# A change to a kernel

A Trainium2 kernel in raw Bass. Each change is traced through the code before it is run; then its result is given, and at the end why.

## The inputs

From the reference program:

~~~python
D_MODEL = 1024
BATCH = 1
SEQ = 512
DEPTH = 2
HEAD_DIM = 64
N_HEADS_A = 8
N_HEADS_B = 8
N_HEADS_C = 8
WIDTH_A = N_HEADS_A * HEAD_DIM
WIDTH_B = N_HEADS_B * HEAD_DIM
WIDTH_C = N_HEADS_C * HEAD_DIM
WIDTH_D = D_MODEL // 2
POOL_WINDOWS = (2, 4, 8, 16)
N_POOL_GROUPS = len(POOL_WINDOWS)
POOL_GROUP_DIM = WIDTH_D // N_POOL_GROUPS
CHUNK = 128
Q_BLOCK = 128
PLE_DIM = 256
N_EXPERT_GROUPS = 4
EXPERTS_PER_GROUP = 4
N_EXPERTS = N_EXPERT_GROUPS * EXPERTS_PER_GROUP
TOP_K_INNER = 2
D_EXPERT = 256
RMS_EPS = 1e-6
N_EVEN = (DEPTH + 1) // 2
N_ODD = DEPTH // 2
EVEN_IN = 2 * WIDTH_A + 3 * WIDTH_B
ODD_IN = 3 * WIDTH_C + N_HEADS_C + WIDTH_D
kernel_name = "hybrid_sgu_stickbreak_fox_pool_hmoe"
_drawn_inputs = setup_inputs
def setup_inputs(seed: int = 0) -> dict:
    key = jax.random.key(seed)
    ks = iter(jax.random.split(key, 32))
    nrm = lambda shape, scale: jax.random.normal(next(ks), shape, jnp.float32) * scale
    gain = lambda shape: 1.0 + 0.02 * jax.random.normal(next(ks), shape, jnp.float32)
    return {
        "x": nrm((BATCH, SEQ, D_MODEL), 1.0),
        "p": nrm((DEPTH, BATCH, SEQ, PLE_DIM), 1.0),
        "norm_mix": gain((DEPTH, D_MODEL)),
        "norm_ffn": gain((DEPTH, D_MODEL)),
        "even_w_in": nrm((N_EVEN, D_MODEL, EVEN_IN), D_MODEL ** -0.5),
        "sgu_w": nrm((N_EVEN, N_HEADS_A, CHUNK, CHUNK), CHUNK ** -0.5),
        "sgu_b": gain((N_EVEN, N_HEADS_A, CHUNK)),
        "sgu_norm": gain((N_EVEN, N_HEADS_A, HEAD_DIM)),
        "even_w_out": nrm((N_EVEN, WIDTH_A + WIDTH_B, D_MODEL), (WIDTH_A + WIDTH_B) ** -0.5),
        "odd_w_in": nrm((N_ODD, D_MODEL, ODD_IN), D_MODEL ** -0.5),
        "forget_bias": jax.random.uniform(next(ks), (N_ODD, N_HEADS_C), jnp.float32, 1.0, 4.0),
        "q_norm": gain((N_ODD, HEAD_DIM)),
        "k_norm": gain((N_ODD, HEAD_DIM)),
        "pool_w": nrm((N_ODD, N_POOL_GROUPS, POOL_GROUP_DIM, POOL_GROUP_DIM), POOL_GROUP_DIM ** -0.5),
        "pool_scale": 1.0 + 0.1 * jax.random.normal(next(ks), (N_ODD, WIDTH_D), jnp.float32),
        "odd_w_out": nrm((N_ODD, WIDTH_C + WIDTH_D, D_MODEL), (WIDTH_C + WIDTH_D) ** -0.5),
        "router_group_w": nrm((DEPTH, D_MODEL, N_EXPERT_GROUPS), D_MODEL ** -0.5),
        "router_group_b": nrm((DEPTH, N_EXPERT_GROUPS), 0.01),
        "router_expert_w": nrm((DEPTH, D_MODEL, N_EXPERTS), D_MODEL ** -0.5),
        "router_expert_b": nrm((DEPTH, N_EXPERTS), 0.01),
        "expert_w_gate": nrm((DEPTH, N_EXPERTS, D_MODEL, D_EXPERT), D_MODEL ** -0.5),
        "expert_w_up": nrm((DEPTH, N_EXPERTS, D_MODEL, D_EXPERT), D_MODEL ** -0.5),
        "expert_w_down": nrm((DEPTH, N_EXPERTS, D_EXPERT, D_MODEL), D_EXPERT ** -0.5),
        "ple_w_proj": nrm((DEPTH, PLE_DIM, D_MODEL), PLE_DIM ** -0.5),
        "ple_norm": gain((DEPTH, D_MODEL)),
        "ple_w_gate": nrm((DEPTH, D_MODEL, D_MODEL), D_MODEL ** -0.5),
    }
def setup_inputs(seed=0):
    import zlib
    import numpy as np
    out = dict(_drawn_inputs(seed))
    spreads = {}
    factors = {'sgu_b': 2.971,
     'sgu_norm': 4.409,
     'q_norm': 8.0,
     'k_norm': 8.0,
     'router_group_b': 22.626,
     'router_expert_b': 9.736,
     'ple_norm': 3.772,
     'norm_ffn': 3.391,
     'pool_scale': 3.436}
    for name, (base, spread) in spreads.items():
        noise = np.random.default_rng([zlib.crc32(name.encode()), seed]).standard_normal(out[name].shape)
        drawn = base * np.exp(spread * noise) if base else spread * noise
        out[name] = __import__('jax').numpy.asarray(drawn.astype(out[name].dtype))
    for name, factor in factors.items():
        out[name] = (out[name] * factor).astype(out[name].dtype)
    return out
~~~

## The kernel

This version passes the check below. Parts that the changes do not touch are left out, as marked.

~~~python
from contextlib import ExitStack
import numpy as np
import concourse.bass as bass
from concourse import mybir
F32 = mybir.dt.float32
F32R = mybir.dt.float32r
BF16 = mybir.dt.bfloat16
I32 = mybir.dt.int32
ALU = mybir.AluOpType
ACT = mybir.ActivationFunctionType
AX = mybir.AxisListType.X
P = 128
D = 1024
S = 512
MT = S // P
KD = D // P
HD = 64
NH = 8
W = NH * HD
DEPTH = 2
PLE = 256
KP = PLE // P
NE = 16
NG = 4
EG = NE // NG
DE = 256
OV = 7
OVT = OV + OV % 2
TILES = NE + OVT
EPS = 1e-6
SCALE = HD ** -0.5
NEG = -1e30
WINDOWS = (2, 4, 8, 16)
BW = P + 16
SMALL = 48
def constants():
    i = np.arange(P)
    ident = np.eye(P, dtype=np.float32)
    strict = np.where(i[None, :] >= i[:, None], NEG, 0.0)
    causal = np.where(i[None, :] > i[:, None], NEG, 0.0)
    before = (i[:, None] < i[None, :]).astype(np.float32)
# ... lines 42 to 62 left out
def trunk(nc, a, out):
    ctx = ExitStack()
    with ctx:
        def sb(name, shape, dt=F32):
            return ctx.enter_context(nc.sbuf_tensor(name, shape, dt))
        def sem(name):
            return ctx.enter_context(nc.semaphore(name))
        def sems(name, n=DEPTH):
            return [sem(f"{name}{i}") for i in range(n)]
        bank = [ctx.enter_context(nc.psum_tensor(f"bank{i}", [P, 512], F32)) for i in range(8)]
        h = sb("h", [P, MT, D])
        def at_(name, offset, shape, dt=F32):
            return nc.alloc_sbuf_tensor_at(name, shape, dt, offset=arena + offset)
        arena = nc.sbuf_base
        sb("arena", [P, 16 * 1024])
        KB = 1024
        xT = at_("xT", 0, [P, KD, S])
        xh = at_("xh", 0, [P, KD, S], F32R)
# ... lines 81 to 84 left out
        xl = at_("xl", 16 * KB, [P, KD, S], F32R)
        wh = at_("wh", 32 * KB, [P, 4, 2, 512], F32R)
        wl = at_("wl", 48 * KB, [P, 4, 2, 512], F32R)
# ... lines 88 to 135 left out
        ident, upto, ones, tril = (cf[:, i, :] for i in range(4))
        identb, strictb, causalb, beforeb, onesb = (cbf[:, i, :] for i in range(5))
        rows = lambda x: x.rearrange("p (m n) -> p m n", m=MT)
        VA, Q = rows(R1[:, 0:MT * W]), rows(R1[:, MT * W:])
        K, V = rows(R2[:, 0:MT * W]), rows(R2[:, MT * W:])
        U = y[:, :, 0:W]
        E = rows(R1[:, :])
# ... lines 143 to 156 left out
        def part(*shape):
            n = int(np.prod(shape))
            at[0] += n
            x = routing[:, at[0] - n:at[0]]
            names = " ".join(f"d{i}" for i in range(len(shape)))
            return x.rearrange(f"p ({names}) -> p {names}", **{f"d{i}": k for i, k in enumerate(shape)})
# ... lines 163 to 181 left out
        xg = nc.dram_tensor("xg", [TILES * P, D], F32, kind="Internal").ap()
        yg = nc.dram_tensor("yg", [TILES * P, D], F32, kind="Internal").ap()
        s_cbf, s_selin = sem("s_cbf"), sem("s_selin")
        s_grow, s_gT, s_gcol, s_sgin, s_wf = sem("s_grow"), sem("s_gT"), sem("s_gcol"), sem("s_sgin"), sem("s_wf")
        s_hi, s_lo, s_un = sem("s_hi"), sem("s_lo"), sem("s_un")
# ... lines 187 to 190 left out
        s_ss, s_rr = sem("s_ss"), sem("s_rr")
        s_t, s_tD, s_tA = sem("s_t"), sem("s_tD"), sem("s_tA")
        s_m, s_mD, s_mA = sem("s_m"), sem("s_mD"), sem("s_mA")
        s_z, s_pr, s_w, s_pt, s_ptv, s_o, s_ov = (sems(n) for n in ("s_z", "s_pr", "s_w", "s_pt", "s_ptv", "s_o", "s_ov"))
        s_qn, s_hs, s_hr = sems("s_qn"), sems("s_hs"), sems("s_hr")
# ... lines 196 to 199 left out
        s_third = sem("s_third")
        s_xh, s_ehi, s_elo, s_eun = (sems(n) for n in ("s_xh", "s_ehi", "s_elo", "s_eun"))
        s_lgx = sem("s_lgx")
        s_oh, s_wn = sems("s_oh"), sem("s_wn")
        s_pl, s_plv, s_pm, s_ph = sem("s_pl"), sem("s_plv"), sem("s_pm"), sem("s_ph")
        s_xn, s_lg = sems("s_xn"), sems("s_lg")
        s_lgv, s_ex, s_sel, s_rank, s_pos = (sem(n) for n in ("s_lgv", "s_ex", "s_sel", "s_rank", "s_pos"))
        s_sc, s_xl, s_gu, s_wd = sems("s_sc"), [sems(f"s_xl{l}_", 2) for l in range(2)], [sems(f"s_gu{l}_", 2) for l in range(2)], [sems(f"s_wd{l}_", 2) for l in range(2)]
        s_tx, s_xv, s_g, s_sil, s_act, s_at, s_atv = (sems(n) for n in ("s_tx", "s_xv", "s_g", "s_sil", "s_act", "s_at", "s_atv"))
        s_dn, s_yD, s_yA, s_st = sems("s_dn"), sems("s_yD"), sems("s_yA"), [sems(f"s_st{l}_", 2) for l in range(2)]
        s_ovi, s_end = sem("s_ovi"), sem("s_end")
        s_gam = [sems(f"s_ga{j}_", MT) for j in range(2)]
        s_cmb, s_e, s_pse, s_gt, s_h = sems("s_cmb"), sem("s_e"), sems("s_pse"), sems("s_gt"), sems("s_h")
        s_dve, s_act_, s_pool = sem("s_dve"), sem("s_actchain"), sem("s_poolchain")
        s_out = sem("s_out")
        def cols(w, c, k=KD):
            return w[:, c * 512:(c + 1) * 512].rearrange("(k p) n -> p k n", p=P)
        wi, wo = a["even_w_in"][0], a["even_w_out"][0]
        oi, oo = a["odd_w_in"][0], a["odd_w_out"][0]
        XD0 = 3 * W + NH
        chunks = [cols(wi, c) for c in (2, 3, 4, 1, 0)] + [cols(wo, 0), cols(wo, 1)]
        first = [0]
        ffn = []
        for l in range(DEPTH):
            ffn.append(len(chunks))
            chunks += [None, cols(a["ple_w_gate"][l], 0), cols(a["ple_w_gate"][l], 1)]
            if l == 0:
                first.append(len(chunks))
                chunks += [cols(oi, 0), cols(oi, 1), cols(oi, 2), oi[:, XD0:XD0 + W].rearrange("(k p) n -> p k n", p=P)]
                chunks += [cols(oo, 0), cols(oo, 1)]
        NIN = [5, 4]
        def chunk_ready(engine, c):
            engine.wait_ge(s_ring[c % 2], 16 * ((c + 1) // 2))
        TM, TF, TY, TP, TQ = range(5)
        GI, GO, GE, GG = range(4)
        SM, SF, SE, SP_ = range(4)
        before_t, before_tm, before_m, before_mD, before_mA = {}, {}, {}, {}, {}
        nt = ntm = nm = nD = nA = 0
        for l in range(DEPTH):
            for which, steps, both in ((TM, KD, 1), (TQ, 8, 0), (TY, [4, 0][l], 1), (TF, KD, 0), (TP, KD, 1)):
                before_t[l, which], before_tm[l, which] = nt, ntm
                nt += steps
                ntm += steps if both else steps // 2
            for which, groups, byD, byA in ((GI, MT * NIN[l], [6, 8][l], [14, 8][l]),
                                            (GO, 2 * MT, 2 * MT, 0), (GE, 2 * MT, 0, 2 * MT), (GG, 2 * MT, 0, 0)):
                before_m[l, which], before_mD[l, which], before_mA[l, which] = nm, nD, nA
                nm, nD, nA = nm + groups, nD + byD, nA + byA
        def turn_bank(l, which, j):
            return bank[5 if which == TY else (j + 4) % 8 if (l, which) == (0, TQ) else j][:, :]
        def steps_turned(l, which, n):
            return before_t[l, which] + n
        def steps_moved(l, which, n):
            return before_tm[l, which] + n
        def groups_done(l, which, n):
            return before_m[l, which] + n
        def movedD(l, which, n):
            return before_mD[l, which] + n
        def movedA(l, which, n):
            return before_mA[l, which] + n
        def by_vector(l, c, m):
            return m % 2 == 0 and not (l == 0 and c >= 3)
        def in_moved(l, c):
            n = sum(by_vector(l, k, m) for k in range(c) for m in range(MT))
            return movedD(l, GI, n), movedA(l, GI, MT * c - n)
        last_group = []
        for l in range(DEPTH):
            last_group += [groups_done(l, GI, MT * (j + 1)) for j in range(NIN[l])]
            last_group += [groups_done(l, which, n * MT) for which, n in ((GO, 1), (GO, 2), (GE, 2), (GG, 1), (GG, 2))]
        split = [c for c in range(len(chunks)) if chunks[c] is not None]
        def unit(c, j):
            return 4 * split.index(c) + j
        def weights(l, v, n):
            third = y[:, 0, W:] if l == 0 else attS[:, 0, 0:512]
            return attB[:, v % 3, 0:n] if v % 3 < 2 else third[:, 0:n]
        def place(e, p, i):
            if isinstance(e, int) and e < 4:
                return e, 1
            return p, i
        def place_down(e, p, i):
            if isinstance(e, int) and e < 3:
                return e, 1
            return 1 - p, i + p
        def gate_up_at(l, b):
            return gu[:, b, :, :] if b < 2 else ring[:, (ffn[l] + 1) % 2, :, :] if b == 2 else y[:, :, :].rearrange("p m (k n) -> p (m k) n", n=512)
        def gate_up_low_at(l, b):
            return glo[:, b, :, :] if b < 2 else ring_low[:, (ffn[l] + 1) % 2, :, :] if b == 2 else y_low[:, :, :]
        def down_at(l, b):
            return wd[:, b, :, :] if b < 2 else ring[:, ffn[l] % 2, 4:8, :].rearrange("p (f n) c -> p f (n c)", f=DE // P)
        def raw(c, j):
            return ring[:, c % 2, 2 * j:2 * j + 2, :]
        block = ctx.enter_context(nc.Block())
        @block.sync
        def _(sp):
            def chunk(c):
                if c >= 2 and c - 2 in split:
                    sp.wait_ge(s_lo, unit(c - 2, 3) + 1)
                elif c >= 2:
                    sp.wait_ge(s_m, last_group[c - 2])
                if chunks[c] is None:
                    l = ffn.index(c)
                    sp.dma_start(ring[:, c % 2, 0:2 * KP, :].rearrange("p (k n) c -> p k (n c)", k=KP),
                                 a["ple_w_proj"][l].rearrange("(k p) n -> p k n", p=P)).then_inc(s_ring[c % 2], 16)
                else:
                    sp.dma_start(ring[:, c % 2, :, :], chunks[c]).then_inc(s_ring[c % 2], 16)
            def load_gu(l, e, p):
                sp.dma_start(gu[:, p, :, 0:DE], a["expert_w_gate"][l, e].rearrange("(k p) f -> p k f", p=P)).then_inc(s_gu[l][p], 16)
                sp.dma_start(gu[:, p, :, DE:], a["expert_w_up"][l, e].rearrange("(k p) f -> p k f", p=P)).then_inc(s_gu[l][p], 16)
            def load_wd(l, e, p):
                sp.dma_start(wd[:, p, :, :], a["expert_w_down"][l, e].rearrange("(k p) n -> p k n", p=P)).then_inc(s_wd[l][p], 16)
            def zero(t0, t1):
                sp.dma_start(xg[t0 * P:t1 * P, :].rearrange("(t p) d -> p t d", p=P),
                             zeros.unsqueeze(1).to_broadcast([P, t1 - t0, D])).then_inc(s_xgz, 16)
# ... lines 312 to 320 left out
            for l in range(DEPTH):
# ... lines 322 to 331 left out
                if l == 0:
                    sp.wait_ge(s_t, steps_turned(0, TY, 4))
                sp.wait_ge(s_ov[l], NH // 2)
                sp.wait_ge(*((s_pm, 4) if l == 0 else (s_pl, 4)))
# ... lines 336 to 338 left out
                chunk(ffn[l])
                sp.wait_ge(s_lo, unit(ffn[l] - 1, 3) + 1)
                for half, name in enumerate(("expert_w_gate", "expert_w_up")):
                    sp.dma_start(gate_up_at(l, 2)[:, :, half * DE:(half + 1) * DE], a[name][l, 2].rearrange("(k p) f -> p k f", p=P))\
                        .then_inc(s_third, 16)
                sp.dma_start(down_at(l, 2), a["expert_w_down"][l, 2].rearrange("(k p) n -> p k n", p=P)).then_inc(s_third, 16)
                sp.wait_ge(s_m, last_group[ffn[l] - 1])
                for e in range(2):
                    load_gu(l, e, e)
# ... lines 348 to 351 left out
                def load_rows(t, p):
                    sp.wait_ge(s_tx[l], 2 * (t - 1))
                    sp.dma_start(xs[p], xg.rearrange("(t p) d -> t p d", p=P)[bass.ds(t, 1), :, :].rearrange("t p d -> p (t d)"))\
                        .then_inc(s_xl[l][p], 16)
                def load(t, p, expert):
                    load_rows(t, p)
                    sp.wait_ge(s_g[l], t - 1)
                    sp.dma_start(gu[:, p, :, 0:DE], a["expert_w_gate"][l, bass.ds(expert, 1)].rearrange("e (k p) f -> p (e k) f", p=P))\
                        .then_inc(s_gu[l][p], 16)
                    sp.dma_start(gu[:, p, :, DE:], a["expert_w_up"][l, bass.ds(expert, 1)].rearrange("e (k p) f -> p (e k) f", p=P))\
                        .then_inc(s_gu[l][p], 16)
# ... lines 363 to 382 left out
                chunk(ffn[l] + 1)
                sp.wait_ge(s_cmb[l], MT)
                chunk(ffn[l] + 2)
                if l == 0:
# ... lines 387 to 392 left out
        def _(sc):
            A = nc.scalar
            chain = [0]
            def link(ins):
                chain[0] += 1
                ins.then_inc(s_act_, 1)
                sc.wait_ge(s_act_, chain[0])
            sc.dma_start(cf[:, :, :], a["c_f"]).then_inc(s_ident, 16)
            for rows_, src in ((slice(0, 16), a["norm_mix"].rearrange("l (k p) -> (l k) p", p=P)),
                               (slice(16, 32), a["norm_ffn"].rearrange("l (k p) -> (l k) p", p=P)),
                               (slice(32, 40), a["sgu_b"][0]),
                               (slice(40, 44), a["pool_scale"][0].rearrange("(g p) -> g p", p=P))):
                sc.dma_start(grow[rows_, :], src).then_inc(s_grow, 16)
            for b, name in enumerate(("q_norm", "k_norm")):
                sc.dma_start(grow[44 + b:45 + b, :].rearrange("p (a d) -> p a d", a=2),
                             a[name].unsqueeze(1).to_broadcast([1, 2, HD])).then_inc(s_grow, 16)
            sc.dma_start(sgw, a["sgu_w"][0].rearrange("h t s -> t h s")).then_inc(s_sgin, 16)
            def load_constants():
                with nc.allow_non_contiguous_dma(reason="narrow weights"):
                    for dst, src in ((small[:, :], a["c_small"]),
# ... lines 413 to 422 left out
                                     (mixg[:, :], a["sgu_norm"][0].rearrange("h d -> (h d)").partition_broadcast(P))):
                        sc.dma_start(dst, src).then_inc(s_const, 16)
            def high(c, j):
                if c == 0:
                    sc.wait_ge(s_in[j], 32)
                elif j == 0:
                    chunk_ready(sc, c)
                q = split.index(c)
                if q and j < 3:
                    sc.wait_ge(s_un, 3 * (q - 1) + j + 1)
                elif q:
                    sc.wait_ge(s_m, last_group[split[q - 1]])
                A.copy(wh[:, j, :, :], raw(c, j)).then_inc(s_hi, 1)
            def highs(c):
                for j in range(4):
                    high(c, j)
            def turn_high(l, which, steps, put):
                for j in steps:
                    sc.wait_ge(s_t, steps_turned(l, which, j + 1))
                    put(j).then_inc(s_tA, 1)
            def stat(l, which, src, dst):
                done = MT * (4 * l + which) + dst
                if done:
                    sc.wait_ge(s_ss, done)
                A.activation(junk, src, ACT.Square, accum_out=ss[:, l, which, dst:dst + 1]).then_inc(s_ss, 1)
            def turn(l, which, n, put):
                for j in range(1, n, 2):
                    sc.wait_ge(s_t, steps_turned(l, which, j + 1))
                    put(j).then_inc(s_tA, 1)
            def output(g):
                c, m = g // MT, g % MT
                sc.dma_start(out[0, m * P:(m + 1) * P, c * 512:(c + 1) * 512], h[:, m, c * 512:(c + 1) * 512]).then_inc(s_out, 16)
            for l in range(DEPTH):
# ... lines 456 to 473 left out
                for c in range(NIN[l] + 1):
                    if l == 0 and c == 3:
                        sc.wait_ge(s_const, 16 * 12)
                        A.copy(wfh[:, :, :], wf[:, :, :]).then_inc(s_wf, 1)
                    if c and c < NIN[l]:
                        highs(first[l] + c)
# ... lines 480 to 487 left out
                    for m in range(MT):
                        if not by_vector(l, k, m):
                            sc.wait_ge(s_m, groups_done(l, GI, MT * k + m + 1))
                            x = dst[k][:, m, :]
                            b = bank[4 * (k % 2) + m][:, :]
# ... lines 493 to 507 left out
                for v in range(4 * NH + 5):
# ... lines 509 to 522 left out
                    if 3 <= v < 4 * NH + 3:
                        u = v - 3
                        n = (u % 4 + 1) * P
                        sc.wait_ge(s_pt[l], u + 1)
                        A.copy(attP[:, u % 2, 0:n], bank[2 + u % 2][:, 0:n]).then_inc(s_ptv[l], 1)
                    if l == 0 and v % 8 == 6 and v <= 30:
                        j = (v - 6) // 8
                        sc.wait_ge(s_t, steps_turned(0, TY, j + 1))
                        A.copy(xh[:, j, :], turn_bank(0, TY, j)).then_inc(s_tA, 1)
                    if l == 1 and v >= 7 and v % 8 == 7:
                        g = (v - 7) // 8
                        sc.wait_ge(s_pm, 4 + g + 1)
                        A.mul(xh[:, 4 + g, :], bank[5][:, :], pscale(g)).then_inc(s_ph, 1)
                    if v >= 12 and v % 8 == 4:
                        pair = (v - 12) // 8
                        sc.wait_ge(s_o[l], pair + 1)
                        A.copy(xh[:, [4, 0][l] + pair, :], bank[6 + pair % 2][:, :]).then_inc(s_oh[l], 1)
                highs(ffn[l] - 1)
                turn(l, TF, KD, lambda j: A.mul(xT[:, j, :], turn_bank(l, TF, j), gffn(l, j)))
# ... lines 542 to 545 left out
                for k in range(KP):
                    A.copy(pT[:, k, :], bank[6 + k][:, :]).then_inc(s_pse[l], 1)
                for g in range(2 * MT):
                    m, c = g // 2, g % 2
                    if g == 2:
                        sc.wait_ge(s_lgv, l + 1)
                        A.activation(exps[:, 1, :, :], exps[:, 0, :, :], ACT.Exp).then_inc(s_ex, 1)
                    sc.wait_ge(s_m, groups_done(l, GE, g + 1))
                    A.copy(E[:, m, c * 512:(c + 1) * 512], bank[2 + g % 4][:, :]).then_inc(s_mA, 1)
                    if c:
                        sc.wait_ge(s_mA, movedA(l, GE, g + 1))
                        stat(l, SE, E[:, m, :], m)
                def silu(e):
                    sc.wait_ge(s_g[l], e + 1)
                    A.activation(sil, bank[2][:, 0:DE], ACT.Silu).then_inc(s_sil[l], 1)
                def rows_high(e):
                    for b in range(2):
                        sc.wait_ge(s_tx[l], 2 * e + b + 1)
                        A.copy(xgh[:, 4 * b:4 * b + 4, :].rearrange("p k n -> p (k n)"), bank[b][:, :]).then_inc(s_xh[l], 1)
                def split_high(e, p, i):
                    b, loads = place(e, p, i)
# ... lines 567 to 572 left out
                    for j in range(4):
                        if not (isinstance(e, int) and e == 0):
                            if j < 3:
                                sc.wait_ge(s_eun[l], 3 * e + (j - 2))
                            else:
                                sc.wait_ge(s_g[l], e)
                        A.copy(ghi[:, 2 * j:2 * j + 2, :], gate_up_at(l, b)[:, 2 * j:2 * j + 2, :]).then_inc(s_ehi[l], 1)
                def act_moved(e):
                    sc.wait_ge(s_at[l], e + 1)
                    A.copy(actT, bank[3][:, 0:DE]).then_inc(s_atv[l], 1)
                def result(e, p):
                    sc.wait_ge(s_dn[l], 2 * e + 2)
                    A.copy(ys[p][:, 512:D], bank[5][:, :]).then_inc(s_yA[l], 1)
                def store(e, p, done):
                    sc.wait_ge(s_yD[l], e + 1)
                    sc.wait_ge(s_yA[l], e + 1)
                    sc.dma_start(yg.rearrange("(t p) d -> t p d", p=P)[bass.ds(e, 1), :, :].rearrange("t p d -> p (t d)"), ys[p])\
                        .then_inc(done, 16)
                def stage(e, p, i, stored, expert, b):
                    silu(e - 1)
                    rows_high(e)
                    split_high(e, p, i)
                    if stored:
                        sc.wait_ge(s_st[l][p], 16 * (i - 1))
                    result(e - 2, p)
                    if expert is not None:
                        sc.dma_start(wd[:, b, :, :], a["expert_w_down"][l, bass.ds(expert, 1)].rearrange("e (k p) n -> p (e k) n", p=P))\
                            .then_inc(s_wd[l][b], 16)
                    act_moved(e - 1)
                    store(e - 2, p, s_st[l][p])
                split_high(0, 0, 0)
                rows_high(0)
                silu(0)
                rows_high(1)
                split_high(1, 1, 0)
                act_moved(0)
                stage(2, 0, 1, False, 3, 0)
                stage(3, 1, 1, False, 4, 1)
                stage(4, 0, 2, True, None, None)
                stage(5, 1, 2, True, 5, 0)
                with sc.Fori(3, NE // 2) as i:
                    for p in range(2):
                        stage(2 * i + p, p, i, True, 2 * i + p, 1 - p)
                sc.wait_ge(s_ovi, l + 1)
                n = sc.value_load(ovi[0:1, OVT:OVT + 1], min_val=0, max_val=OVT // 2)
                with sc.If(n > 0):
                    with sc.Fori(0, n) as i:
                        for p in range(2):
                            expert = sc.value_load(ovi[0:1, bass.ds(2 * i + p, 1)], min_val=0, max_val=NE - 1)
                            stage(2 * i + (p + NE), p, i + NE // 2, True, expert, 1 - p)
                sc.sem_inc(s_last, 1)
                sc.wait_ge(s_st[l][0], 16 * n + 16 * (NE // 2 - 1))
                silu(2 * n + (NE - 1))
                result(2 * n + (NE - 2), 0)
                store(2 * n + (NE - 2), 0, s_st[l][0])
                act_moved(2 * n + (NE - 1))
                sc.wait_ge(s_st[l][1], 16 * n + 16 * (NE // 2 - 1))
                result(2 * n + (NE - 1), 1)
                store(2 * n + (NE - 1), 1, s_st[l][1])
                sc.wait_ge(s_st[l][0], 16 * n + 16 * NE // 2)
                sc.wait_ge(s_st[l][1], 16 * n + 16 * NE // 2)
                sc.sem_inc(s_end, 1)
                highs(ffn[l] + 1)
                for m in range(MT):
                    sc.wait_ge(s_cmb[l], m + 1)
                    if m == MT - 1:
                        turn_high(l, TP, range(KD), lambda j: A.copy(xh[:, j, :], turn_bank(l, TP, j)))
                    stat(l, SP_, h[:, m, :], m)
                highs(ffn[l] + 2)
                sc.wait_ge(s_rr, 4 * l + SP_ + 1)
                for g in range(2 * MT):
                    c, m = g // MT, g % MT
                    if l == 0 and g == MT:
                        for j in range(3):
                            high(first[1], j)
                    sc.wait_ge(s_m, groups_done(l, GG, g + 1))
                    if g >= 2:
                        sc.wait_ge(s_h[l], g - 1)
                    A.activation(gate[:, g % 2, :], bank[4 * c + m][:, :], ACT.Sigmoid, scale=rr[:, l, SP_, m:m + 1])\
                        .then_inc(s_gt[l], 1)
                    if l == 1 and g:
                        sc.wait_ge(s_h[1], g)
                        output(g - 1)
                if l == 0:
                    high(first[1], 3)
            sc.wait_ge(s_h[1], 2 * MT)
            output(2 * MT - 1)
            sc.wait_ge(s_out, 16 * 2 * MT)
        @block.gpsimd
        def _(pool):
            G = nc.gpsimd
            chain = [0]
            def link(ins):
                chain[0] += 1
                ins.then_inc(s_pool, 1)
                pool.wait_ge(s_pool, chain[0])
            pool.dma_start(cbf[:, :, :], a["c_bf"]).then_inc(s_cbf, 16)
            G.memset(zeros, 0.0).then_inc(s_zero, 1)
            link(G.memset(pw[:, :], -0.5))
            def root(dst, src, n, width, done):
                link(G.tensor_scalar(dst, src, 1.0 / n, EPS, ALU.mult, ALU.add))
                G.tensor_tensor(dst, dst, pw[:, 0:width], ALU.pow).then_inc(done, 1)
            def stat(l, which):
                pool.wait_ge(s_ss, MT * (4 * l + which + 1))
                root(rr[:, l, which, :], ss[:, l, which, :], D, MT, s_rr)
            for l in range(DEPTH):
# ... lines 679 to 704 left out
        def _(dve):
            Ve = nc.vector
            chain = [0]
            def link(ins):
                chain[0] += 1
                ins.then_inc(s_dve, 1)
                dve.wait_ge(s_dve, chain[0])
            def turn(l, which, n, put):
                for j in range(0, n, 2):
                    dve.wait_ge(s_t, steps_turned(l, which, j + 1))
                    put(j).then_inc(s_tD, 1)
            def over(x, n):
                return x.unsqueeze(2).to_broadcast([P, MT, n])
            def first_max(values, n, top, mask, t):
                link(Ve.tensor_reduce(top, values, AX, ALU.max))
                link(Ve.tensor_tensor(t[0], values, over(top, n), ALU.is_ge))
                link(Ve.tensor_tensor(t[1], t[0], small[:, NE - n:NE].unsqueeze(1).to_broadcast([P, MT, n]), ALU.mult))
                link(Ve.tensor_reduce(mxs[:, 7, :], t[1], AX, ALU.max))
                link(Ve.tensor_tensor(mask, t[1], over(mxs[:, 7, :], n), ALU.is_equal))
            def low(c, j):
                dve.wait_ge(s_hi, unit(c, j) + 1)
                Ve.tensor_tensor(wl[:, j, :, :], raw(c, j), f32(wh[:, j, :, :]), ALU.subtract).then_inc(s_lo, 1)
            def lows(c):
                for j in range(4):
                    low(c, j)
            def turn_low(l, which, steps, gain=None):
                for j in steps:
                    dve.wait_ge(s_tA, steps_moved(l, which, j + 1))
                    x, b = xl[:, j, :], turn_bank(l, which, j)
                    if gain:
                        ins = Ve.scalar_tensor_tensor(x, b, gain(j), f32(xh[:, j, :]), ALU.mult, ALU.subtract)
                    else:
                        ins = Ve.tensor_tensor(x, b, f32(xh[:, j, :]), ALU.subtract)
                    ins.then_inc(s_tD, 1)
            dve.wait_ge(s_gT, 1)
            Ve.tensor_copy(gcol[:, :], bank[7][:, 0:46]).then_inc(s_gcol, 1)
            dve.wait_ge(s_gcol, 1)
            for l in range(DEPTH):
# ... lines 743 to 755 left out
                for c in range(NIN[l] + 1):
                    if l == 0 and c == 4:
                        dve.wait_ge(s_wf, 1)
                        Ve.tensor_tensor(wfl[:, :, :], wf[:, :, :], f32(wfh[:, :, :]), ALU.subtract).then_inc(s_wf, 1)
                    if c == 1:
                        for j in range(3):
# ... lines 762 to 798 left out
                    if l == 1 and c == 2:
                        dve.wait_ge(s_fl, 1)
                        Ve.scalar_tensor_tensor(lf[:, 3, :, :], lf[:, 0, :, :], 0.0, lf[:, 2, :, :], ALU.min, ALU.subtract).then_inc(s_fc, 1)
                    if c == 0:
                        continue
                    k = c - 1
                    for m in range(MT):
                        if by_vector(l, k, m):
                            dve.wait_ge(s_m, groups_done(l, GI, MT * k + m + 1))
                            Ve.tensor_scalar(dst[k][:, m, :], bank[4 * (k % 2) + m][:, :], rr[:, l, SM, m:m + 1], None, ALU.mult)\
                                .then_inc(s_mD, 1)
# ... lines 810 to 841 left out
                def pair_out(pair):
                    dve.wait_ge(s_oh[l], pair + 1)
                    k = [4, 0][l] + pair
                    Ve.tensor_tensor(xl[:, k, :], bank[6 + pair % 2][:, :], f32(xh[:, k, :]), ALU.subtract).then_inc(s_ov[l], 1)
                for v in range(4 * NH + 6):
                    if v < 4 * NH:
# ... lines 848 to 875 left out
                    if l == 0 and v % 8 == 7 and v <= 31:
                        j = (v - 7) // 8
                        dve.wait_ge(s_tA, steps_moved(0, TY, j + 1))
                        Ve.tensor_tensor(xl[:, j, :], turn_bank(0, TY, j), f32(xh[:, j, :]), ALU.subtract).then_inc(s_tD, 1)
                    if l == 1 and v >= 5 and v % 8 == 5 and v <= 29:
                        dve.wait_ge(s_pl, (v - 5) // 8 + 1)
                        Ve.tensor_copy(pT2, bank[4][:, :]).then_inc(s_plv, 1)
                    if l == 1 and v >= 8 and v % 8 == 0:
                        g = (v - 8) // 8
                        dve.wait_ge(s_ph, g + 1)
                        Ve.scalar_tensor_tensor(xl[:, 4 + g, :], bank[5][:, :], pscale(g), f32(xh[:, 4 + g, :]),
                                                ALU.mult, ALU.subtract).then_inc(s_y[1], 1)
                lows(ffn[l] - 1)
                for g in range(2 * MT):
                    c, m = g // MT, g % MT
                    dve.wait_ge(s_m, groups_done(l, GO, g + 1))
                    hh = h[:, m, c * 512:(c + 1) * 512]
                    Ve.tensor_tensor(hh, hh, bank[4 * c + m][:, :], ALU.add).then_inc(s_mD, 1)
# ... lines 894 to 909 left out
                first_max(le[:, :, :], NE, mxs[:, 2, :], mask2[:, :, :], (t16[:, 0, :, :], t16[:, 1, :, :]))
                Ve.tensor_tensor(exps[:, 0, :, 4:5], mxs[:, 2, :].unsqueeze(2), mxs[:, 1, :].unsqueeze(2), ALU.subtract).then_inc(s_lgv, 1)
                Ve.tensor_tensor(selb[:, :, :], mask1[:, :, :], mask2[:, :, :], ALU.add).then_inc(s_sel, 1)
                dve.wait_ge(s_mD, movedD(l, GO, 2 * MT))
                dve.wait_ge(s_pg[l], 32)
                def normalised(m):
                    Ve.scalar_tensor_tensor(y[:, m, :], h[:, m, :], rr[:, l, SF, m:m + 1], frow, ALU.mult, ALU.mult).then_inc(s_xn[l], 1)
# ... lines 917 to 954 left out
                def rows_low(e):
                    for b in range(2):
                        dve.wait_ge(s_xh[l], 2 * e + b + 1)
                        part = lambda x: x[:, 4 * b:4 * b + 4, :].rearrange("p k n -> p (k n)")
                        Ve.tensor_tensor(part(xgl), bank[b][:, :], f32(part(xgh)), ALU.subtract).then_inc(s_xv[l], 1)
                def split_low(e, b):
                    for j in range(4):
                        dve.wait_ge(s_ehi[l], 4 * e + j + 1)
                        unit_ = slice(2 * j, 2 * j + 2)
                        Ve.tensor_tensor(gate_up_low_at(l, b)[:, unit_, :], gate_up_at(l, b)[:, unit_, :], f32(ghi[:, unit_, :]), ALU.subtract).then_inc(s_elo[l], 1)
                def activations(e):
                    dve.wait_ge(s_sil[l], e + 1)
                    Ve.tensor_tensor(act, sil, bank[2][:, DE:2 * DE], ALU.mult).then_inc(s_act[l], 1)
                def result(e, p):
                    dve.wait_ge(s_dn[l], 2 * e + 1)
                    Ve.tensor_copy(ys[p][:, 0:512], bank[4][:, :]).then_inc(s_yD[l], 1)
                def stage(e, p, i, stored):
                    activations(e - 1)
                    rows_low(e)
                    split_low(e, place(e, p, i)[0])
                    if stored:
                        dve.wait_ge(s_st[l][p], 16 * (i - 1))
                    result(e - 2, p)
                split_low(0, 0)
                rows_low(0)
                activations(0)
                rows_low(1)
                split_low(1, 1)
                stage(2, 0, 1, False)
                dve.wait_ge(s_rr, 4 * l + SE + 1)
                dve.wait_ge(s_pg[l], 32)
                for m in range(MT):
                    if m == 2:
                        stage(3, 1, 1, False)
                    ins = Ve.scalar_tensor_tensor(E[:, m, :], E[:, m, :], rr[:, l, SE, m:m + 1], pgain, ALU.mult, ALU.mult)
                link(ins)
                stage(4, 0, 2, True)
                stage(5, 1, 2, True)
                with dve.Fori(3, NE // 2) as i:
                    for p in range(2):
                        stage(2 * i + p, p, i, True)
                n = dve.value_load(ovi[0:1, OVT:OVT + 1], min_val=0, max_val=OVT // 2)
                with dve.If(n > 0):
                    with dve.Fori(0, n) as i:
                        for p in range(2):
                            stage(2 * i + (p + NE), p, i + NE // 2, True)
                dve.wait_ge(s_st[l][0], 16 * n + 16 * (NE // 2 - 1))
                activations(2 * n + (NE - 1))
                result(2 * n + (NE - 2), 0)
                dve.wait_ge(s_st[l][1], 16 * n + 16 * (NE // 2 - 1))
                result(2 * n + (NE - 1), 1)
                lows(ffn[l] + 1)
                for m in range(MT):
                    dve.wait_ge(s_gam[0][m], 16 * (l + 1))
                    link(Ve.scalar_tensor_tensor(h[:, m, :], y[:, m, :], wts[:, 0, m:m + 1], h[:, m, :], ALU.mult, ALU.add))
                    dve.wait_ge(s_gam[1][m], 16 * (l + 1))
                    Ve.scalar_tensor_tensor(h[:, m, :], G2[:, m, :], wts[:, 1, m:m + 1], h[:, m, :], ALU.mult, ALU.add).then_inc(s_cmb[l], 1)
                turn_low(l, TP, range(KD))
                lows(ffn[l] + 2)
                for g in range(2 * MT):
                    c, m = g // MT, g % MT
                    if l == 0 and g == MT:
                        for j in range(3):
                            low(first[1], j)
                    dve.wait_ge(s_gt[l], g + 1)
                    part = slice(c * 512, (c + 1) * 512)
                    link(Ve.tensor_tensor(E[:, m, part], E[:, m, part], gate[:, g % 2, :], ALU.mult))
                    Ve.tensor_tensor(h[:, m, part], h[:, m, part], E[:, m, part], ALU.add).then_inc(s_h[l], 1)
                if l == 0:
                    low(first[1], 3)
        @block.tensor
        def _(pe):
            T = nc.tensor
            both = (TM, TY, TP)
            def turn_step(l, which, j, m, src):
                mm = T.transpose(turn_bank(l, which, j)[:, m * P:(m + 1) * P], src(j, m), ident)
                if m == MT - 1:
                    mm.then_inc(s_t, 1)
            def turn(l, which, steps, src, ready=None):
                for j in steps:
                    for m in range(MT):
                        if ready:
                            ready(j, m)
                        turn_step(l, which, j, m, src)
            def turn_by_tile(l, which, steps, src, ready):
                for m in range(MT):
                    ready(m)
                    for j in steps:
                        turn_step(l, which, j, m, src)
            def turned(l, which, n):
                pe.wait_ge(s_tD, steps_moved(l, which, n if which in both else (n + 1) // 2))
                pe.wait_ge(s_tA, steps_moved(l, which, n if which in both else n // 2))
            def three(dst, x0, x1, w0, w1, start, stop):
                T.matmul(dst, x0, w0, start=start, stop=False)
                T.matmul(dst, x0, w1, start=False, stop=False)
                return T.matmul(dst, x1, w0, start=False, stop=stop)
            def product(c, banks, before=None):
                for j in range(4):
                    pe.wait_ge(s_lo, unit(c, j) + 1)
                    for k in (2 * j, 2 * j + 1):
                        if before and k:
                            before(k)
                        for m in range(MT):
                            if before and k == 0:
                                before(0, m)
                            tok = slice(m * P, (m + 1) * P)
                            mm = three(banks[m][:, :], xh[:, k, tok], xl[:, k, tok], wh[:, j, k % 2, :], wl[:, j, k % 2, :],
                                       k == 0, k == KD - 1)
                            if k == KD - 1:
                                mm.then_inc(s_m, 1)
                    if j < 3:
                        mm.then_inc(s_un, 1)
            def group(dst, m, w, nk, x=None):
                for k in range(nk):
                    mm = T.matmul(dst, (x if x is not None else xT)[:, k, m * P:(m + 1) * P], w(k), start=(k == 0), stop=(k == nk - 1))
                return mm
            pe.wait_ge(s_ident, 16)
            for l in range(DEPTH):
                hrow = lambda j, m: h[:, m, j * P:(j + 1) * P]
                if l == 0:
                    turn_by_tile(0, TM, range(KD - 1), hrow, lambda m: pe.wait_ge(s_in[m], 16))
                    pe.wait_ge(s_grow, 16 * 6)
                    T.transpose(bank[7][:, 0:46], grow[:, :], ident[0:46, 0:46]).then_inc(s_gT, 1)
                    pe.wait_ge(s_gcol, 1)
                    turn(0, TM, [KD - 1], hrow)
                else:
                    turn_by_tile(1, TM, range(KD // 2), hrow, lambda m: pe.wait_ge(s_h[0], m + 1))
                    turn_by_tile(1, TM, range(KD // 2, KD), hrow, lambda m: pe.wait_ge(s_h[0], MT + m + 1))
                def with_first_chunk(k, m=0):
                    if k == 0:
# ... lines 1085 to 1106 left out
                def cumulate(k, m=0):
                    if k == 6:
                        pe.wait_ge(s_fc, 1)
                        pe.wait_ge(s_mD, in_moved(1, 2)[0])
                        pe.wait_ge(s_mA, in_moved(1, 2)[1])
                        for i in range(MT):
                            for j in range(i + 1):
                                mm = T.matmul(bank[7][0:NH, i * P:(i + 1) * P], lf[:, 3, j, :], upto if i == j else ones,
                                              start=(j == 0), stop=(j == i))
                        mm.then_inc(s_fa, 1)
# ... lines 1117 to 1130 left out
                def heads_input(j, m):
                    if m == 0 and j % 4 == 0:
                        pe.wait_ge(s_mD, in_moved(l, NIN[l] - 1 + j // 4)[0])
                        pe.wait_ge(s_mA, in_moved(l, NIN[l] - 1 + j // 4)[1])
# ... lines 1135 to 1137 left out
                def mix(g):
                    if g == 0:
                        pe.wait_ge(s_qn[0], 1)
                    else:
                        pe.wait_ge(s_y[0], 2 * g)
                    for b in range(2):
                        hd = 2 * g + b
                        mm = T.matmul(bank[4][:, 256 * b:256 * b + 256], sguT[:, hd, :], VA[:, :, hd * HD:(hd + 1) * HD], start=True, stop=True)
                    mm.then_inc(s_pm, 1)
                def mixed_turned(j):
                    pe.wait_ge(s_y[0], 2 * j + 2)
                    if j:
                        turned(0, TY, j)
                    turn(0, TY, [j], lambda j, m: y[:, m, j * P:(j + 1) * P])
                def pool_means(g):
                    if g:
                        pe.wait_ge(s_plv, g)
                    for j in range(MT):
                        width = BW if j < MT - 1 else P
                        mm = T.matmul(bank[4][:, j * P:j * P + width], y[:, j, W + g * P:W + (g + 1) * P],
                                      bands[:, 1 if j == 0 else 0, g, 0:width], start=(j == 0), stop=(j == MT - 1),
                                      skip_group_check=True)
                    mm.then_inc(s_pl, 1)
                def pool_mix(g):
                    pe.wait_ge(s_plv, g + 1)
                    if g:
                        pe.wait_ge(s_y[1], g)
                    T.matmul(bank[5][:, :], poolw[:, g, :], pT2, start=True, stop=True).then_inc(s_pm, 1)
# ... lines 1166 to 1208 left out
                def with_out_projection(k, m=0):
                    if m:
                        return
                    if l == 0 and k < 4:
                        turned(0, TY, k + 1)
                    if l == 1 and k < 4 or l == 0 and k >= 4:
                        pe.wait_ge(s_ov[l], k % 4 + 1)
                    if l == 1 and k >= 4:
                        pe.wait_ge(s_y[1], k - 4 + 1)
                for c in range(2):
                    product(ffn[l] - 2 + c, bank[4 * c:4 * c + 4], None if c else with_out_projection)
                turn(l, TF, range(KD), lambda j, m: h[:, m, j * P:(j + 1) * P],
                     lambda j, m: pe.wait_ge(s_mD, movedD(l, GO, MT * (j // 4) + m + 1)) if j % 4 == 0 else None)
                pe.wait_ge(s_const, 16 * 12)
                for k in range(KD):
# ... lines 1224 to 1239 left out
                def embed(g):
                    if g >= 4:
                        pe.wait_ge(s_mA, movedA(l, GE, g - 3))
                    group(bank[2 + g % 4][:, :], g // 2, lambda k: wp[:, k, (g % 2) * 512:(g % 2 + 1) * 512], KP, pT).then_inc(s_m, 1)
                embed(0)
                pe.wait_ge(s_sel, l + 1)
# ... lines 1246 to 1256 left out
                def rows_turned(e, p, i):
                    pe.wait_ge(s_xl[l][p], 16 * i + 16)
                    turn_rows(e, p)
                def turn_rows(e, p):
                    for b in range(2):
                        for k in range(4):
                            mm = T.transpose(bank[b][:, k * P:(k + 1) * P], xs[p][:, (4 * b + k) * P:(4 * b + k + 1) * P], ident)
                        mm.then_inc(s_tx[l], 1)
                def gate_up(e, b):
                    pe.wait_ge(s_xv[l], 2 * e + 2)
                    for j in range(4):
                        pe.wait_ge(s_elo[l], 4 * e + j + 1)
                        for k in (2 * j, 2 * j + 1):
                            mm = three(bank[2][:, :], xgh[:, k, :], xgl[:, k, :], ghi[:, k, :], gate_up_low_at(l, b)[:, k, :], k == 0, k == KD - 1)
                        mm.then_inc((s_eun if j < 3 else s_g)[l], 1)
                def act_turned(e):
                    pe.wait_ge(s_act[l], e + 1)
                    for f in range(DE // P):
                        mm = T.transpose(bank[3][:, f * P:(f + 1) * P], act[:, f * P:(f + 1) * P], ident)
                    mm.then_inc(s_at[l], 1)
                def down(e, p, i):
                    b, loads = place_down(e, p, i)
                    if b == 2:
                        pe.wait_ge(s_third, 48 * (l + 1))
                    else:
                        pe.wait_ge(s_wd[l][b], 16 * loads)
                    pe.wait_ge(s_atv[l], e + 1)
                    if not (isinstance(e, int) and e == 0):
                        pe.wait_ge(s_yD[l], e)
                        pe.wait_ge(s_yA[l], e)
                    for c in range(2):
                        for f in range(DE // P):
                            mm = T.matmul(bank[4 + c][:, :], actT[:, f * P:(f + 1) * P], down_at(l, b)[:, f, c * 512:(c + 1) * 512],
                                          start=(f == 0), stop=(f == DE // P - 1))
                        mm.then_inc(s_dn[l], 1)
                rows_turned(0, 0, 0)
                gate_up(0, 0)
                rows_turned(1, 1, 0)
                act_turned(0)
                gate_up(1, 1)
                def stage(e, p, i):
                    rows_turned(e, p, i)
                    down(e - 2, p, i - 1)
                    act_turned(e - 1)
                    gate_up(e, place(e, p, i)[0])
                stage(2, 0, 1)
                stage(3, 1, 1)
                stage(4, 0, 2)
                stage(5, 1, 2)
                with pe.Fori(3, NE // 2) as i:
                    for p in range(2):
                        stage(2 * i + p, p, i)
                pe.wait_ge(s_ovi, l + 1)
                n = pe.value_load(ovi[0:1, OVT:OVT + 1], min_val=0, max_val=OVT // 2)
                with pe.If(n > 0):
                    with pe.Fori(0, n) as i:
                        for p in range(2):
                            stage(2 * i + (p + NE), p, i + NE // 2)
                down(2 * n + (NE - 2), 0, n + (NE // 2 - 1))
                act_turned(2 * n + (NE - 1))
                down(2 * n + (NE - 1), 1, n + (NE // 2 - 1))
                turn_by_tile(l, TP, range(KD), hrow, lambda m: pe.wait_ge(s_cmb[l], m + 1))
                for c in range(2):
                    product(ffn[l] + 1 + c, bank[4 * c:4 * c + 4],
                            None if c else lambda k, m=0: turned(l, TP, max(k, m) + 1) if k == 0 or k >= 4 else None)
                pe.wait_ge(s_gt[l], 2 * MT)
_OUT = ((1, 512, 1024), "float32")
def kernel(**inputs):
    import numpy as _np
    import concourse.bacc as _bacc
    from concourse import mybir as _mybir
    from concourse.bass_utils import run_bass_kernel_spmd as _run
    nc = _bacc.Bacc("TRN2", target_bir_lowering=False, num_devices=1)
    arrays, aps = {}, {}
    for name, value in {**inputs, **constants()}.items():
        v = _np.ascontiguousarray(value)
        arrays[f"in_{name}_dram"] = v
        aps[name] = nc.dram_tensor(f"in_{name}_dram", v.shape, _mybir.dt.from_np(v.dtype), kind="ExternalInput").ap()
    out = nc.dram_tensor("out_dram", _OUT[0], _mybir.dt.from_np(_np.dtype(_OUT[1])), kind="ExternalOutput").ap()
    trunk(nc, aps, out)
    r = _run(nc, [arrays], core_ids=[0])
    return r.results[0]["out_dram"]
~~~

## The check

Each version is built for the chip and then run in the instruction-level simulator with its race detector on. The run must end, and the outputs must be finite and agree with the reference within bounds. A version can fail by a data race, a semaphore race, a deadlock, NaN or inf, wrong values, a read of memory that it has not written, or a refusal by the build. The simulator fills memory that was never written with NaN and refuses most reads of bytes that still belong to an earlier tile.

## Change 1, to the kernel above

~~~diff
--- before.py
+++ after.py
@@ -244,6 +244,9 @@
                                             (GO, 2 * MT, 2 * MT, 0), (GE, 2 * MT, 0, 2 * MT), (GG, 2 * MT, 0, 0)):
                 before_m[l, which], before_mD[l, which], before_mA[l, which] = nm, nD, nA
                 nm, nD, nA = nm + groups, nD + byD, nA + byA
+        def ple_turn(q):
+            b = q % 4
+            return bank[4 + b][:, :].rearrange("p (k n) -> p k n", k=2), slice(2 * b, 2 * b + 2), slice(q // 4 * 256, q // 4 * 256 + 256)
         def turn_bank(l, which, j):
             return bank[5 if which == TY else (j + 4) % 8 if (l, which) == (0, TQ) else j][:, :]
         def steps_turned(l, which, n):
@@ -635,8 +638,9 @@
                 highs(ffn[l] + 1)
                 for m in range(MT):
                     sc.wait_ge(s_cmb[l], m + 1)
-                    if m == MT - 1:
-                        turn_high(l, TP, range(KD), lambda j: A.copy(xh[:, j, :], turn_bank(l, TP, j)))
+                    if m % 2:
+                        turn_high(l, TP, range(m // 2 * 4, m // 2 * 4 + 4),
+                                  lambda q: A.copy(xh[:, ple_turn(q)[1], ple_turn(q)[2]], ple_turn(q)[0]))
                     stat(l, SP_, h[:, m, :], m)
                 highs(ffn[l] + 2)
                 sc.wait_ge(s_rr, 4 * l + SP_ + 1)
@@ -1009,7 +1013,11 @@
                     link(Ve.scalar_tensor_tensor(h[:, m, :], y[:, m, :], wts[:, 0, m:m + 1], h[:, m, :], ALU.mult, ALU.add))
                     dve.wait_ge(s_gam[1][m], 16 * (l + 1))
                     Ve.scalar_tensor_tensor(h[:, m, :], G2[:, m, :], wts[:, 1, m:m + 1], h[:, m, :], ALU.mult, ALU.add).then_inc(s_cmb[l], 1)
-                turn_low(l, TP, range(KD))
+                    if m % 2:
+                        for q in range(m // 2 * 4, m // 2 * 4 + 4):
+                            dve.wait_ge(s_tA, steps_moved(l, TP, q + 1))
+                            src, ks, tok = ple_turn(q)
+                            Ve.tensor_tensor(xl[:, ks, tok], src, f32(xh[:, ks, tok]), ALU.subtract).then_inc(s_tD, 1)
                 lows(ffn[l] + 2)
                 for g in range(2 * MT):
                     c, m = g // MT, g % MT
@@ -1315,10 +1323,29 @@
                 down(2 * n + (NE - 2), 0, n + (NE // 2 - 1))
                 act_turned(2 * n + (NE - 1))
                 down(2 * n + (NE - 1), 1, n + (NE // 2 - 1))
-                turn_by_tile(l, TP, range(KD), hrow, lambda m: pe.wait_ge(s_cmb[l], m + 1))
-                for c in range(2):
-                    product(ffn[l] + 1 + c, bank[4 * c:4 * c + 4],
-                            None if c else lambda k, m=0: turned(l, TP, max(k, m) + 1) if k == 0 or k >= 4 else None)
+                c = ffn[l] + 1
+                for half in range(2):
+                    for m in (2 * half, 2 * half + 1):
+                        pe.wait_ge(s_cmb[l], m + 1)
+                        for j in range(KD):
+                            if half and m % 2 == 0 and j % 2 == 0:
+                                turned(l, TP, j // 2 + 1)
+                            mm = T.transpose(ple_turn(j // 2)[0][:, j % 2, m % 2 * P:(m % 2 + 1) * P], hrow(j, m), ident)
+                            if m % 2 and j % 2:
+                                mm.then_inc(s_t, 1)
+                    for j in range(4):
+                        pe.wait_ge(s_lo, unit(c, j) + 1)
+                        turned(l, TP, half * 4 + j + 1)
+                        for k in (2 * j, 2 * j + 1):
+                            for m in (2 * half, 2 * half + 1):
+                                tok = slice(m * P, (m + 1) * P)
+                                mm = three(bank[m][:, :], xh[:, k, tok], xl[:, k, tok], wh[:, j, k % 2, :], wl[:, j, k % 2, :],
+                                           k == 0, k == KD - 1)
+                                if k == KD - 1:
+                                    mm.then_inc(s_m, 1)
+                        if half and j < 3:
+                            mm.then_inc(s_un, 1)
+                product(c + 1, bank[4:8])
                 pe.wait_ge(s_gt[l], 2 * MT)
 _OUT = ((1, 512, 1024), "float32")
 def kernel(**inputs):
~~~

### Trace

1. Hunks in order.
 - New `ple_turn(q)`: view of `bank[4 + q%4]` as [P, 2, 256], k slice `2b:2b+2`, token slice `q//4*256` of width 256.
 - ACT: the TP `turn_high` moves from `m == MT - 1` to m = 1 (q 0..3) and m = 3 (q 4..7). It touches `xh`, `s_t`, `s_tA`.
 - DVE: `turn_low(l, TP, ...)` after the combine loop becomes inline subtracts at m = 1 and m = 3. These touch `xl`, `s_tA`, `s_tD`.
 - PE: `turn_by_tile` and two `product` calls become two halves of transposes (banks 4..7) plus products of m = 0,1 then m = 2,3 (banks 0..3), followed by `product(c + 1, bank[4:8])`. Semaphores: `s_cmb`, `s_t`, `s_tD`, `s_tA`, `s_lo`, `s_m`, `s_un`.

2. Geometry of the transposes. In half 0, m=0, j=0 the output is bank 4, columns 0:128. With j=1 it is bank 4, columns 256:384. With m=1, j=0 it is columns 128:256. For j=7 the bank is 7 (`j // 2` = 3), and `j % 2` = 1 selects the upper 256. Element (kk, t) of q=0's view is therefore transposed block k = kk for token t in 0..255. `xh[:, 0:2, 0:256]` receives exactly that. For q=7: bank 7, k 6:8, tokens 256:512, and half 1 fills it from m = 2,3 using `m % 2` = 0,1. In half 1, `ple_turn(j // 2)` uses q 0..3 only for its bank view, and q 4..7 name the same banks. All of K by tokens is covered once.

3. Counts on `s_t`. The increment fires for m odd and j odd: j = 1,3,5,7 in each half, 8 in all. The bookkeeping reserves KD = 8 for TP, and `both` is 1, so `s_tA` and `s_tD` also reserve 8. ACT issues 4+4 and DVE issues 4+4. Does the q-th increment mean the q-th bank? At m=1, j=1 bank 4 is whole: m=0 came earlier, and the Trainium skill on TensorE says matmuls start and complete in program order. So `s_t` at base+1 certifies q=0, and base+5 certifies q=4 in half 1.

4. Can half 1 overwrite a bank still being read? At m=2, j=0 PE runs `turned(l, TP, 1)`, so both `s_tD` and `s_tA` show q=0 moved. At j=2 it requires 2, and at j=6 it requires 4. Odd j shares its bank with j-1, and m=3 follows on the same queue. ACT reads bank 4+b before DVE does, since DVE waits `steps_moved(l, TP, q + 1)` on `s_tA`. PE writes a different bank meanwhile. That satisfies the bank × quadrant rule the Trainium skill gives under PSUM.

5. Earlier readers of banks. The last `result` reads banks 4 (DVE) and 5 (ACT). `act_moved` reads bank 3, `silu` and `activations` read bank 2, and the row copies read 0 and 1. ACT's final stores wait `s_yD`/`s_yA`, then `s_end` follows. DVE's own reads precede its combine in queue order, but queue order alone is not completion. The stores wait on `s_yD`, and the last activation must have finished for `s_act` to let PE produce `s_at`. The combine waits `s_gam`, gathers of stored rows; their issue on gpsimd is not printed. The removed PE call also began with `s_cmb >= 1` and wrote all eight banks there, so the new first access to each bank comes no earlier than that. Nothing new opens here.

6. Product, half 0. At j=0 PE waits `s_lo` unit(c,0)+1 and `turned(.., 1)`, and uses k = 0,1, tokens 0..255: q=0's data exactly. At j=3 it waits 4 and uses k = 6,7. Half 1 waits 5..8, and q=4+j covers k 2j,2j+1 and tokens 256..511. `start` at k==0 opens banks 0,1 and later 2,3, one group per bank. Transposes clear has_written only in banks 4..7, so interleaving harms no open group.

7. Weight reuse. `wh` and `wl` of chunk c must survive to half 1. Next writer is `highs(ffn[l] + 2)`: j < 3 waits `s_un >= 3*(q-1)+j+1`, and j = 3 waits `s_m` at `last_group`. `s_un` is raised only when `half and j < 3`, three times, each after the second use of unit j. `s_m` gets 2 increments in half 0 and 2 in half 1, the fourth at m=3, so `groups_done(l, GG, 4)` means both halves finished. `low` follows `s_hi` of that unit, so `wl` is protected as well.

8. Does it deadlock? ACT: `highs(ffn+1)`, m=0 stat, m=1 waits cmb 2 then `s_t`+1..4. PE half 0 transposes need only cmb 1 and 2. DVE at m=1 has already queued its increment to cmb 2 before waiting `s_tA`. After q=0..3 DVE proceeds to m=2,3. PE half 0 products need `s_lo` from `lows(ffn+1)`, which precede the loop. Half 1 needs cmb 3 and 4, which DVE issues before its q=4 wait. ACT q=4..7 waits on PE half 1 transposes, which wait on nothing later. ACT's `highs(ffn+2)` comes after the loop and PE half 1 does not need it. The graph has an order in both layers.

9. Final product. `product(c + 1, bank[4:8])` overwrites the transposes with no `before`. Half 1, j=3 already waited `turned(l, TP, 8)`, so banks 4..7 are read out and all of `xh`/`xl` is written. Sigmoids read bank 0 only at `groups_done(.., 1)`, a finished bank. The end wait `s_gt` is unchanged.

10. Earlier writes to `xh` and `xl`: they now happen after cmb 2 rather than cmb 4. Is anything in those 32 KB live during combines 2 and 3? The combine reads `y`, `G2`, `h`, `wts`; `stat` writes `junk`. The passing code wrote `junk` for m = 3 after filling `xh`, with PE reading `xh` afterwards, so `junk` is not on `xh`. For `xl` there is only the same order without a proof. The placement of `G2`, `y` and `wts` lies in left-out lines. One hint: SP waits `s_cmb[l] >= MT` before `chunk(ffn[l] + 2)`, which would suit a `G2` in the ring. The hint is not proof, and this stays open as an unseen placement. Previous PE reads of `xh`/`xl` precede these transposes in PE order and reach ACT through `s_t` and DVE through `s_tA`.

11. Combine on `h`. PE transposes and ACT `stat` read h[:, m] after cmb m+1, while DVE writes h[:, m+1]: disjoint bytes. The first gate writes to `h` wait for `s_gt`. That sigmoid needs `rr` after all four stats. It also needs group 0 of `s_m`, which now comes from half 0, before the half 1 transposes of h[:, 2] and h[:, 3]. But before its sigmoid ACT runs `highs(ffn+2)`, whose j=3 waits all four groups, later than those transposes. Closed by `sc.wait_ge(s_m, last_group[split[q - 1]])`.

12. Operands. ACT and DVE read fp32 PSUM [P,2,256] and write SBUF [P,2,256] with row step 512. The subtract has one PSUM input. All are legal. `f32` already takes sliced views of three free shapes. Reusing `c` in the PE block shadows loop variables.

13. Weighing: counts, banks, weights and waits all close. The riskiest new access is the half 1 transpose into bank 4+b, closed by `turned(l, TP, j // 2 + 1)`. What remains is the earlier write of `xh`/`xl` against placements not printed. The forecast is a pass.

Verdict before the run: it passes the check (chance of passing: 88 in 100).

### Result

The version passed the check.

## Why change 1 passed

A near version failed with a data race:

~~~text
PsumBankConflict: PSUM bank conflict (core 0): Activation READ(bank4) and the earlier PE WRITE(bank4) both use PSUM bank 4, partitions 0-31, and nothing orders them: the earlier instruction is PE instruction #1769 and engine Activation is only synchronized with PE instructions through #1768.
Prior Instruction I-6276 :  PE Matmult out=[dt.float32@bank4_set+384:[[512, 128], [1, 128]]] in=[dt.float32@cf_set:[[512, 128], [1, 128]], dt.float32@h_set+1152:[[4096, 128], [1, 128]]] start_tensor_calc=True stop_tensor_calc=True is_transpose=True tile_size=(128, 128) tile_position=(0, 0)  update:S[s_t]++1
[cut]
~~~

From that version to this one (the hunks that bear on the fault; one other is left out):

~~~diff
--- before.py
+++ after.py
@@ -246,5 +246,6 @@
                 nm, nD, nA = nm + groups, nD + byD, nA + byA
         def ple_turn(q):
-            return bank[4 + q % KD // 2][:, q % 2 * 256:q % 2 * 256 + 256], slice(q // KD * 256, q // KD * 256 + 256)
+            b = q % 4
+            return bank[4 + b][:, :].rearrange("p (k n) -> p k n", k=2), slice(2 * b, 2 * b + 2), slice(q // 4 * 256, q // 4 * 256 + 256)
         def turn_bank(l, which, j):
             return bank[5 if which == TY else (j + 4) % 8 if (l, which) == (0, TQ) else j][:, :]
@@ -639,6 +640,6 @@
                     sc.wait_ge(s_cmb[l], m + 1)
                     if m % 2:
-                        turn_high(l, TP, range(m // 2 * KD, m // 2 * KD + KD),
-                                  lambda q: A.copy(xh[:, q % KD, ple_turn(q)[1]], ple_turn(q)[0]))
+                        turn_high(l, TP, range(m // 2 * 4, m // 2 * 4 + 4),
+                                  lambda q: A.copy(xh[:, ple_turn(q)[1], ple_turn(q)[2]], ple_turn(q)[0]))
                     stat(l, SP_, h[:, m, :], m)
                 highs(ffn[l] + 2)
@@ -1014,8 +1015,8 @@
                     Ve.scalar_tensor_tensor(h[:, m, :], G2[:, m, :], wts[:, 1, m:m + 1], h[:, m, :], ALU.mult, ALU.add).then_inc(s_cmb[l], 1)
                     if m % 2:
-                        for q in range(m // 2 * KD, m // 2 * KD + KD):
+                        for q in range(m // 2 * 4, m // 2 * 4 + 4):
                             dve.wait_ge(s_tA, steps_moved(l, TP, q + 1))
-                            src, tok = ple_turn(q)
-                            Ve.tensor_tensor(xl[:, q % KD, tok], src, f32(xh[:, q % KD, tok]), ALU.subtract).then_inc(s_tD, 1)
+                            src, ks, tok = ple_turn(q)
+                            Ve.tensor_tensor(xl[:, ks, tok], src, f32(xh[:, ks, tok]), ALU.subtract).then_inc(s_tD, 1)
                 lows(ffn[l] + 2)
                 for g in range(2 * MT):
@@ -1328,14 +1329,13 @@
                         pe.wait_ge(s_cmb[l], m + 1)
                         for j in range(KD):
-                            if half and m % 2 == 0:
-                                turned(l, TP, j + 1)
-                            place_ = ple_turn(half * KD + j)[0][:, m % 2 * P:(m % 2 + 1) * P]
-                            mm = T.transpose(place_, hrow(j, m), ident)
-                            if m % 2:
+                            if half and m % 2 == 0 and j % 2 == 0:
+                                turned(l, TP, j // 2 + 1)
+                            mm = T.transpose(ple_turn(j // 2)[0][:, j % 2, m % 2 * P:(m % 2 + 1) * P], hrow(j, m), ident)
+                            if m % 2 and j % 2:
                                 mm.then_inc(s_t, 1)
                     for j in range(4):
                         pe.wait_ge(s_lo, unit(c, j) + 1)
+                        turned(l, TP, half * 4 + j + 1)
                         for k in (2 * j, 2 * j + 1):
-                            turned(l, TP, half * KD + k + 1)
                             for m in (2 * half, 2 * half + 1):
                                 tok = slice(m * P, (m + 1) * P)
~~~

The weakest point is PSUM sharing between the PE transposes and the ACT and DVE reads. Each of banks 4..7 now holds two k blocks. The copy of a bank must not start until its last transpose is done: `if m % 2 and j % 2:` increments `s_t` only after m=1, j=1 has written columns 384:512 of bank 4, and PE goes on to bank 5. In the other direction, `turned(l, TP, j // 2 + 1)` holds the half 1 write until the whole bank has been moved.

The near version used `if m % 2:` and a view of one 256-column half of a bank. Its increment after j=0 released ACT to read columns 0:256 of bank 4, while the j=1 transpose wrote the same bank. The message names that write: `bank4_set+384`, PE #1769, with ACT synchronized only through #1768. Its half 1 had the same gap by reading, from the same `if m % 2:` (not run separately).

The rule comes from the message and from the Trainium skill's PSUM page: two engines on one bank and 32-partition quadrant must be ordered even when their columns are disjoint. That page describes a hardware error and wrong data for such an overlap on the chip.

The trace in hindsight. The forecast was right. Steps 3 and 4 decided it: step 3 counts 4 increments per half, 8 in all, against the KD = 8 reserved, and shows that each certifies a whole bank. Step 4 gives the write-after-read side and the rule by bank × quadrant. Step 10 rested on left-out lines: the placement of `G2`, `y` and `wts` against the earlier `xh` and `xl` writes stayed open, and its ring remark was a guess. Step 5 left the gpsimd gather issue unprinted. The pass settles both doubts for the simulator only; it does not settle them for the chip.

To carry over. When transposes for several k blocks are packed into one PSUM bank, check that the semaphore releasing a reader fires after the bank's last write, and that the wait before rewriting covers every read of that bank, not just those of the same columns.
